# A change to a kernel

A Trainium2 kernel in raw Bass. Each change is traced through the code before it is run; then its result is given, and at the end why.

## The inputs

From the reference program:

~~~python
D_MODEL = 2048
BATCH = 1
SEQ = 256
DEPTH = 2
FFN_HIDDEN = ((8 * D_MODEL + 3 * 256 - 1) // (3 * 256)) * 256
SC_WIDTH = D_MODEL // 2
SC_KERNEL = 3
DN_HEADS = 8
DN_HEAD_DIM = 128
DN_WIDTH = DN_HEADS * DN_HEAD_DIM
DN_CONV = 4
DN_CHUNK = 64
HY_WIDTHS = [SC_WIDTH, SC_WIDTH, SC_WIDTH, 3 * DN_WIDTH, DN_WIDTH, DN_HEADS, DN_HEADS]
HY_COLS = sum(HY_WIDTHS)
NSA_HEADS = 16
NSA_KV_HEADS = 4
NSA_HEAD_DIM = 128
NSA_KV_WIDTH = NSA_KV_HEADS * NSA_HEAD_DIM
CMP_BLOCK = 32
CMP_STRIDE = 16
CMP_HIDDEN = 2 * NSA_HEAD_DIM
SEL_BLOCK = 64
N_SELECT = 16
WINDOW = 512
SEL_Q_BLOCK = 16
WIN_Q_BLOCK = 128
NSA_WIDTHS = [NSA_HEADS * NSA_HEAD_DIM] + [NSA_KV_WIDTH] * 6 + [3 * NSA_HEADS]
NSA_COLS = sum(NSA_WIDTHS)
ATTN_SCALE = NSA_HEAD_DIM ** -0.5
ROPE_THETA = 10000.0
LN_EPS = 1e-5
NORM_EPS = 1e-6
NEG_INF = -1e30
DEEPNORM_ALPHA = (2 * DEPTH) ** 0.25
DEEPNORM_BETA = (8 * DEPTH) ** -0.25
N_EVEN = (DEPTH + 1) // 2
N_ODD = DEPTH // 2
~~~

The reference program's inputs, by name, type and shape:

~~~text
x: float32 [1, 256, 2048]
positions: int32 [1, 256]
ln_mix_g: float32 [2, 2048]
ln_mix_b: float32 [2, 2048]
ln_ffn_g: float32 [2, 2048]
ln_ffn_b: float32 [2, 2048]
ffn_w_in: float32 [2, 2048, 11264]
ffn_w_out: float32 [2, 5632, 2048]
hy_w_in: float32 [1, 2048, 7184]
sc_conv_w: float32 [1, 3, 1024]
dn_conv_w: float32 [1, 4, 3072]
dn_a_log: float32 [1, 8]
dn_dt_bias: float32 [1, 8]
dn_norm_w: float32 [1, 128]
hy_w_out: float32 [1, 2048, 2048]
nsa_w_in: float32 [1, 2048, 5168]
cmp_pos_k: float32 [1, 32, 128]
cmp_w1_k: float32 [1, 4096, 256]
cmp_w2_k: float32 [1, 256, 128]
cmp_pos_v: float32 [1, 32, 128]
cmp_w1_v: float32 [1, 4096, 256]
cmp_w2_v: float32 [1, 256, 128]
nsa_w_out: float32 [1, 2048, 2048]
~~~

## The kernel

This version passes the check below. Parts that the changes do not touch are left out, as marked.

~~~python
from contextlib import ExitStack
import numpy as np
import concourse.bass as bass
from concourse import mybir
F32 = mybir.dt.float32
F32R = mybir.dt.float32r
I32 = mybir.dt.int32
ALU = mybir.AluOpType
ACT = mybir.ActivationFunctionType
AX = mybir.AxisListType
ds = bass.ds
P = 128
D = 2048
KT = D // P
SEQ = 256
NT = SEQ // P
DEPTH = 2
FFN = ((8 * D + 3 * 256 - 1) // (3 * 256)) * 256
FT = FFN // P
CH = 512
# ... lines 21 to 23 left out
NH, NG = 16, 4
HPG = NH // NG
DH = 128
CMPB, STRIDE = 32, 16
NCMP = SEQ // STRIDE - CMPB // STRIDE + 1
NCG = NCMP * NG
CMPH = 2 * DH
# ... lines 31 to 33 left out
SCALE = DH ** -0.5
# ... lines 35 to 41 left out
BLOCKS = (1, 2, 4, 8, 16, 32, 64)
def at(c, i=None, per=0):
    return c if i is None else i * per + c
class Plan:
    def __init__(self):
# ... lines 47 to 55 stand in the diff
            s, c = s + slabs, c + chunks
def trunk(nc, x_in, positions, ln_mix_g, ln_mix_b, ln_ffn_g, ln_ffn_b, ffn_w_in, ffn_w_out,
          hy_w_in, sc_conv_w, dn_conv_w, dn_a_log, dn_dt_bias, dn_norm_w, hy_w_out,
          nsa_w_in, cmp_pos_k, cmp_w1_k, cmp_w2_k, cmp_pos_v, cmp_w1_v, cmp_w2_v, nsa_w_out,
          inv_freq, ln_by_feature, end_positions, out, stop=None):
    plan = Plan()
    S, C = plan.slab, plan.chunk
    ctx = ExitStack()
    with ctx:
# ... lines 65 to 67 left out
        def sb(name, shape, dt=F32, offset=None):
            size = 4 * int(np.prod(shape[1:]))
            if offset is None:
# ... lines 71 to 76 left out
        xt_hi = sb("xt_hi", [P, KT, SEQ], F32R)
        xt_lo = sb("xt_lo", [P, KT, SEQ], F32R)
        x = sb("x", [P, NT, D])
        a_hi = sb("a_hi", [P, 4, SEQ], F32R)
        a_lo = sb("a_lo", [P, 4, SEQ], F32R)
        big_at = place[0]
        big = sb("big", [P, 12288])
        yt = sb("yt", [P, KT, SEQ])
# ... lines 85 to 87 left out
        ones = sb("ones", [P, P])
# ... lines 89 to 99 left out
        sm = sb("sm", [P, 16, 16])
        misc_w = sb("misc_w", [P, 136])
# ... lines 102 to 122 left out
        ba_out = gb_flat[:, 0:SEQ]
# ... lines 124 to 130 left out
        gates_out = ksT[:, 0, 0, :]
# ... lines 132 to 141 left out
        posT = part(2 * CMPB, "p (b l) -> p b l", b=2)
# ... lines 143 to 150 left out
        angle = yt_flat[:, 2048:2240].rearrange("p (a n) -> p a n", a=3)
        turns = yt_flat[:, 2240:2432].rearrange("p (a n) -> p a n", a=3)
# ... lines 153 to 158 left out
        gates = sm[:, 8:14, :].rearrange("p a b -> p (a b)").rearrange("p (t n) -> p t n", t=NT)
        blk_n, blk_w = CMPB * NCG, CMPB * NCG + P - NCG
        blk_at = (gb_at, big_at)
        blk_hi = [sb(f"blk_hi{b}", [P, blk_w], F32R, offset=blk_at[b]) for b in range(2)]
        blk_lo = [sb(f"blk_lo{b}", [P, blk_w], F32R, offset=blk_at[b] + 4 * D) for b in range(2)]
# ... lines 164 to 170 left out
        pair_free = [sem(f"pair_free{n}") for n in range(2)]
        sp_ready = [sem(f"sp_ready{n}") for n in range(4)]
        sp_free = [sem(f"sp_free{n}") for n in range(4)]
        x_in_sem, small_in, nsa_in = sem("x_in_sem"), sem("small_in"), sem("nsa_in")
        gb_in, out_done = sem("gb_in"), sem("out_done")
        consts, pool_chain, x_scaled = sem("consts"), sem("pool_chain"), sem("x_scaled")
        dve, act_done = sem("dve"), sem("act_done")
        var_ready, std_ready, nmr_ready, x_normed = sem("var_ready"), sem("std_ready"), sem("nmr_ready"), sem("x_normed")
        xt_hi_ready, xt_lo_ready = sem("xt_hi_ready"), sem("xt_lo_ready")
# ... lines 180 to 194 left out
        uses([("ba",)])
# ... lines 196 to 214 left out
        uses([("ffn", 0, n) for n in range(2 * FFN // CH)])
        uses([("xT", 2, u) for u in range(8)])
        uses([("gates",), ("kh",), ("kcmp",), ("kcmpT",), ("vh",), ("vcmp",)])
        uses([("kv", b, a) for b in range(2) for a in range(2)])
# ... lines 219 to 225 left out
        uses([("ffn", 1, n) for n in range(2 * FFN // CH)])
        def sp_bank(name):
            return bank[4 + K[name] % 4]
        def wait_sp(eng, name, i=None, per=0):
            eng.wait_ge(sp_ready[K[name] % 4], at(K[name] // 4 + 1, i, per // 4))
# ... lines 231 to 237 stand in the diff
        FP, n_fp = {}, 0
        def hands(names):
            nonlocal n_fp
            for name in names:
# ... lines 242 to 252 left out
        def _(sp):
# ... lines 254 to 261 left out
            def small(name, w):
                lo = w.shape[-1] - P
                slab(S[name], w[:, lo:lo + P].rearrange("(k p) n -> p k n", p=P),
                     lambda v: v.rearrange("p (k n) -> p k n", k=KT))
            def chunk(s, w, col, i=None, per=0):
                for quad in range(4):
                    slab(s + quad, cols(w, quad, col), as_in, i, per)
            def outer(name, w, n):
                with sp.Fori(0, n // 4) as i:
                    for j in range(4):
                        slab(S[name] + j, w[ds(i * 512 + j * P, P), :], lambda v: v, i, 4)
            def ffn(name, layer):
                w = ffn_w_in[layer]
                for j in range(2):
                    chunk(S[name] + 4 * j, w, slice(j * FFN, j * FFN + CH))
                with sp.Fori(0, 5) as i:
                    for n in range(4):
                        chunk(S[name] + 8 + 4 * n, w, ds(i * 2 * CH + (n // 2 + 1) * CH + (n % 2) * FFN, CH), i, 16)
                outer("fout" + name[-1], ffn_w_out[layer], FT)
# ... lines 281 to 289 stand in the diff
            for j in range(2):
                for n, lo in enumerate((SC, 2 * SC, 0)):
                    chunk(S["sc"] + 12 * j + 4 * n, w, slice(lo + j * CH, lo + (j + 1) * CH))
            outer("out0", hy_w_out[0], KT)
# ... lines 294 to 302 stand in the diff
                             lambda v: v.rearrange("p (l n) -> p l n", l=8))
                for n in range(4):
                    chunk(S["kv"] + 4 * n, w, slice(3072 + n * CH, 3072 + (n + 1) * CH))
                for j in range(4):
                    chunk(S["q"] + 4 * j, w, slice(j * CH, (j + 1) * CH))
                outer("out1", nsa_w_out[0], KT)
                ffn("ffn1", 1)
            for n in range(2 * NT):
                sp.wait_ge(out_ready, n + 1)
                rows, col = slice(n // 2 * P, (n // 2 + 1) * P), slice(n % 2 * D // 2, (n % 2 + 1) * D // 2)
# ... lines 313 to 315 left out
        def _(pool):
            def bcast(ap, n):
                return ap.rearrange("(a n) -> a n", a=1).to_broadcast([P, n])
            count = [0]
            def own(ins):
                count[0] += 1
                ins.then_inc(pool_chain, 1)
                pool.wait_ge(pool_chain, count[0])
            def select(ap, pattern, base, mult, fill):
                own(pool.affine_select(out=ap, in_=ap, pattern=pattern, compare_op=ALU.is_ge, fill=fill,
                                       base=base, channel_multiplier=mult))
            own(pool.memset(ident[:, :], 0.0))
            pool.affine_select(out=ident[:, :], in_=ident[:, :], pattern=[[-1, P]], compare_op=ALU.not_equal, fill=1.0,
                               base=0, channel_multiplier=1).then_inc(ident_ready, 1)
            for m, v in ((ones, 1.0), (upper, 1.0), (neg_lower, 0.0), (blk_mask, 0.0)):
                own(pool.memset(m[:, :] if len(m.shape) == 2 else m[:, :, :], v))
            select(upper[:, :], [[1, P]], 0, -1, 0.0)
            select(neg_lower[:, :], [[1, P]], 0, -1, NEG)
            for n, b in enumerate(BLOCKS):
                v = blk_mask[:, n, :].rearrange("p (m a r) -> p m a r", a=2, r=b)[:, :, 1, :]
                own(pool.memset(v, 1.0))
# ... lines 337 to 341 left out
            pool.dma_start(misc_w[:, 0:96], dn_conv_w).then_inc(small_in, 16)
            pool.dma_start(misc_w[:, 96:120], sc_conv_w).then_inc(small_in, 16)
            pool.dma_start(norm_w, bcast(dn_norm_w[0], DH)).then_inc(small_in, 16)
            pool.dma_start(misc_w[:, 120:128], bcast(dn_a_log[0], DNH)).then_inc(small_in, 16)
            pool.dma_start(misc_w[:, 128:136], bcast(dn_dt_bias[0], DNH)).then_inc(small_in, 16)
            def layer_norm(n, g, b):
                pool.wait_ge(gb_free, n + 1)
                if n:
                    pool.wait_ge(x_scaled, NT * n)
                for a, v in enumerate((g, b)):
                    pool.dma_start(gb[:, a, :], bcast(v, D)).then_inc(gb_in, 16)
                pool.dma_start(lnT[:, :, :], ln_by_feature[:, n, :, :]).then_inc(gb_in, 16)
                pool.wait_ge(gb_in, 48 * (n + 1))
                last = 2 * DEPTH - 1 if stop != "l0" else 1
                if n < last:
                    for bk in range(4):
                        wait_sp(pool, ("xT", n + 1, 4 + bk))
                else:
                    return
                for t in range(NT):
# ... lines 362 to 368 stand in the diff
                        own(pool.memset(m[:, t, :], v))
# ... lines 370 to 387 stand in the diff
            return raw[:, h // 2 % RAW_SLOTS, h % 2 * 1024:h % 2 * 1024 + 1024], h % HL_SLOTS
        def outer_src(name):
            return hT if name[0] == "f" else yt
        @block.scalar
        def _(act):
            h_next = [0]
            def halves(count, i=None, per=0):
                for _ in range(count):
                    h = h_next[0]
                    if h >= 2 * total_slabs:
                        return
                    src, slot = half_of(h)
                    if h % 2 == 0:
                        act.wait_ge(slab_in[h // 2 % RAW_SLOTS], at(16 * (h // 2 // RAW_SLOTS + 1), i, 2 * per))
                    if h >= HL_SLOTS:
                        act.wait_ge(half_used, at(h - HL_SLOTS + 1, i, per))
                    act.activation(w_hi[:, slot, :], src, ACT.Copy).then_inc(w_hi_ready, 1)
                    h_next[0] += 1
# ... lines 406 to 409 left out
            def chunk_in(c, i=None, per=0):
                act.wait_ge(half_used, at(chunk_end[c], i, 16 * per))
                return pair(c)
            def split_xt(m):
                for q in range(4):
                    if m == 0:
                        for u in (2 * q, 2 * q + 1):
                            wait_sp(act, ("xT", m, u))
                            ins = act.activation(xt_hi[:, 2 * u:2 * u + 2, :], sp_bank(("xT", m, u))[:, :].rearrange("p (a t) -> p a t", a=2),
                                                 ACT.Copy)
                        ins.then_inc(xt_hi_ready, 1)
                        continue
# ... lines 422 to 427 stand in the diff
                    act.wait_ge(half_used, at(2 * (S[name] + kt) - 6, i, 8))
                    col = kt if i is None else ds(i * 4 + kt, 1)
                    s_ = src[:, col, :]
                    act.activation(a_hi[:, kt % 4, :], s_, ACT.Copy).then_inc(a_hi_ready, 1)
                def quad(kt, i=None):
# ... lines 433 to 439 stand in the diff
            def ln(n, last=False):
                def normalise(t):
# ... lines 442 to 447 stand in the diff
                    act.wait_ge(var_ready, NT * n + t + 1)
                    act.activation(rstd[:, t:t + 1], mv[:, t, 1:2], ACT.Sqrt, bias=eps_ln[:, :]).then_inc(std_ready, 1)
                    if t == 0 and not last:
                        normalise(0)
                if not last:
                    normalise(1)
            def ffn(layer):
                c0, k0 = C[f"ffn{layer}"], K[("ffn", layer, 0)]
                n_sg = layer * (FFN // CH)
                def gate(c, n, i=None):
                    b = chunk_in(c, i, 2)
# ... lines 459 to 462 left out
                    ins.then_inc(pair_free[c % 2], 1)
                def put_hT(k, f, i=None):
                    for a in range(2):
                        act.wait_ge(sp_ready[(k + a) % 4], at((k + a) // 4 + 1, i, 1))
                        col = slice(f + 2 * a, f + 2 * a + 2) if i is None else ds(i * 8 + f + 2 * a, 2)
                        dst = hT[:, col, :]
                        act.activation(dst, bank[4 + (k + a) % 4][:, :].rearrange("p (a t) -> p a t", a=2),
                                       ACT.Copy).then_inc(sp_free[(k + a) % 4], 1)
# ... lines 471 to 481 left out
                for a in range(2):
                    act.wait_ge(sp_free[(k0 + 20 + a) % 4], (k0 + 20 + a) // 4 + 1)
                outer(f"fout{layer}", FT)
            def last_cols(name, n):
# ... lines 486 to 500 stand in the diff
                ins.then_inc(pair_free[c % 2], 1)
            def qkv_turn(i):
                for j in range(2):
                    halves(8, i, 16)
                    c = C["qkv"] + j
                    b = chunk_in(c, i, 1)
                    act.wait_ge(stage_free, at(j + 1, i, 2))
                    for n in range(2):
                        ins = act.activation(conv_in[:, j, 2 * n:2 * n + 2, :],
                                             b[n][:, :].rearrange("p (f t) -> p f t", f=2), ACT.Copy)
                    ins.then_inc(pair_free[c % 2], 1)
            loop_over(3, 16, qkv_turn)
            for j in range(2):
                for n in range(3):
                    halves(8)
                    if n == 0:
                        c = C["sc"] + 3 * j
                        b = chunk_in(c)
                        act.wait_ge(stage_free, 7 + j)
                        for a in range(2):
                            ins = act.activation(conv_in[:, j, 2 * a:2 * a + 2, :],
                                                 b[a][:, :].rearrange("p (f t) -> p f t", f=2), ACT.Copy)
                        ins.then_inc(pair_free[c % 2], 1)
# ... lines 524 to 531 left out
            soft, expA = sm[:, 9, :], misc_w[:, 120:128]
            act.wait_ge(for_act, 1)
            done(act.activation(soft, sm[:, 8, :], ACT.Exp, scale=-1.0))
# ... lines 535 to 538 left out
            done(act.activation(sm[:, 6, :], sm[:, 4, :], ACT.Exp))
            done(act.activation(sm[:, 14, 8:16], sm[:, 14, 8:16], ACT.Exp))
            wait_sp_read(act, ("ba",))
            done(act.activation(sm[:, 2, :].rearrange("p (t h) -> p t h", t=NT), sm[:, 0:2, 0:8], ACT.Sigmoid))
# ... lines 543 to 559 left out
            def put(name, dst, n=512):
                wait_sp(act, name)
                act.activation(dst, sp_bank(name)[:, 0:n].rearrange("p (h d) -> p h d", h=4), ACT.Copy)\
# ... lines 563 to 569 left out
            for t in range(NT):
# ... lines 571 to 579 left out
                for hh in range(2):
                    n_ss += 1
                    act.wait_ge(for_act, n_ss)
                    done(act.activation(sm[:, 11, 4 * hh:4 * hh + 4], sm[:, 10, 4 * hh:4 * hh + 4], ACT.Sqrt,
                                        bias=eps_nm[:, :], scale=1.0 / DH))
# ... lines 585 to 588 left out
            outer("out0", KT)
# ... lines 590 to 592 left out
            ln(1, stop == "l0")
            if stop == "l0":
                return
            def rotary_tables():
                act.wait_ge(for_act, 15)
                for r, n in ((slice(0, P), slice(0, 2)), (slice(0, NCG), slice(2, 3))):
                    m = 2 if n.start == 0 else 1
                    half_n = DH // 2
                    sv = sinb[r] if m == 2 else sinc[r].rearrange("p (t n) -> p t n", t=1)
                    cv = cosb[r] if m == 2 else cosc[r].rearrange("p (t n) -> p t n", t=1)
# ... lines 603 to 623 stand in the diff
                               ACT.Copy).then_inc(sp_free[K[name] % 4], 1)
            for b in range(2):
                if b:
                    halves(3)
                    put_hT(("kh",))
# ... lines 629 to 631 left out
                c = C["w1"] + b
                sums = chunk_in(c)[0][0:NCG, 0:CMPH]
                act.activation(cmp_h[0:NCG], sums, ACT.Gelu_apprx_tanh).then_inc(pair_free[c % 2], 1)
            n_rope = 15
            def rope_stage(c, n):
                b = chunk_in(c)
                act.wait_ge(for_act, n_rope + n)
                for t in range(NT):
                    ins = act.activation(rope_in[:, t, :], b[t][:, :], ACT.Copy)
                ins.then_inc(pair_free[c % 2], 1)
            for n in range(4):
# ... lines 643 to 649 left out
                if n == 1:
                    name = ("vcmp",)
                    wait_sp(act, name)
                    act.activation(vcmp[0:NCMP], sp_bank(name)[0:NCMP, :].rearrange("p (g d) -> p g d", g=NG), ACT.Copy)\
                       .then_inc(sp_free[K[name] % 4], 1)
                c = C["kv"] + n
# ... lines 656 to 658 left out
                b = chunk_in(c)
                for t in range(NT):
                    ins = act.activation(vs[:, n // 2, t, :], b[t][:, :], ACT.Copy)
                ins.then_inc(pair_free[c % 2], 1)
            for j in range(4):
                halves(8)
                rope_stage(C["q"] + j, 2 + j)
            att = n_rope + 6
            for g in range(NG):
                for t in range(NT):
# ... lines 669 to 685 left out
                    act.activation(pT_cmp[0:NCMP], sp_bank(name)[0:NCMP, :], ACT.Copy).then_inc(sp_free[K[name] % 4], 1)
                    for b in range(2):
                        for k in range(t + 1):
                            name = ("pT", g, t, b, k)
                            wait_sp(act, name)
                            act.activation(pT_buf[b][:, k, :], sp_bank(name)[:, :], ACT.Copy).then_inc(sp_free[K[name] % 4], 1)
# ... lines 692 to 700 left out
        def _(dv):
            h_next = [0]
            n_own, n_pe, n_act = [0], [0], [0]
            def own(ins, i=None, per=0):
                n_own[0] += 1
                ins.then_inc(dve, 1)
                dv.wait_ge(dve, at(n_own[0], i, per))
# ... lines 708 to 718 left out
            def halves(count, i=None, per=0):
                for _ in range(count):
                    h = h_next[0]
                    if h >= 2 * total_slabs:
                        return
                    src, slot = half_of(h)
                    dv.wait_ge(w_hi_ready, at(h + 1, i, per))
                    dv.tensor_tensor(w_lo[:, slot, :], src, w_hi[:, slot, :].bitcast(F32), ALU.subtract)\
                      .then_inc(w_lo_ready, 1)
                    h_next[0] += 1
# ... lines 729 to 735 left out
            def chunk_in(c, i=None, per=0):
                dv.wait_ge(half_used, at(chunk_end[c], i, 16 * per))
                return pair(c)
            def chunk_staged(c, i=None, per=0):
                dv.wait_ge(pair_free[c % 2], at(c // 2 + 1, i, per))
# ... lines 741 to 744 left out
            def split_xt(m):
                if m:
                    dv.wait_ge(gb_in, 48 * m)
                for q in range(4):
                    if m == 0:
                        dv.wait_ge(xt_hi_ready, q + 1)
                        for u in (2 * q, 2 * q + 1):
                            v = slice(2 * u, 2 * u + 2)
                            dv.tensor_tensor(xt_lo[:, v, :], sp_bank(("xT", m, u))[:, :].rearrange("p (a t) -> p a t", a=2),
                                             xt_hi[:, v, :].bitcast(F32), ALU.subtract).then_inc(sp_free[K[("xT", m, u)] % 4], 1)
                        mark().then_inc(xt_lo_ready, 1)
                        continue
                    for u in (2 * q, 2 * q + 1):
                        name = ("xT", m, u)
                        wait_sp(dv, name)
                        for a in range(2):
                            kt = 2 * u + a
                            src = sp_bank(name)[:, a * SEQ:(a + 1) * SEQ]
# ... lines 763 to 768 stand in the diff
                      .then_inc(xt_lo_ready, 1)
            def outer(name, n):
                src = outer_src(name)
                def split(kt, i=None):
                    dv.wait_ge(a_hi_ready, at(A0[name] + kt + 1, i, 4))
                    col = kt if i is None else ds(i * 4 + kt, 1)
                    s_ = src[:, col, :]
                    dv.tensor_tensor(a_lo[:, kt % 4, :], s_, a_hi[:, kt % 4, :].bitcast(F32), ALU.subtract)\
                      .then_inc(a_lo_ready, 1)
                def quad(kt, i=None):
# ... lines 779 to 785 stand in the diff
            def ln(n, last=False):
                name = ("out0", "fout0", "out1", "fout1")[n]
                if n:
                    dv.wait_ge(x_scaled, NT * n)
                else:
                    dv.wait_ge(x_in_sem, 16 * NT)
                def add(t):
                    for c in range(4):
                        v = x[:, t, c * CH:(c + 1) * CH]
                        ins = dv.scalar_tensor_tensor(v, v, ALPHA, bank[4 * t + c][:, :], ALU.mult, ALU.add)
                    own(ins)
                def moments(t):
                    for c in range(4):
                        ins = dv.bn_stats(stats[:, t, c, :], x[:, t, c * CH:(c + 1) * CH])
                    own(ins)
                    dv.bn_aggr(mv[:, t, :], stats[:, t, :, :].rearrange("p c s -> p (c s)")).then_inc(var_ready, 1)
                def scale(t):
                    dv.wait_ge(std_ready, NT * n + t + 1)
                    own(dv.reciprocal(rstd[:, t:t + 1], rstd[:, t:t + 1]))
# ... lines 805 to 807 left out
                def result(t):
                    for c in range(2):
                        v, w = x[:, t, c * D // 2:(c + 1) * D // 2], slice(c * D // 2, (c + 1) * D // 2)
                        own(dv.scalar_tensor_tensor(v, v, mv[:, t, 0:1], gb[:, 0, w], ALU.subtract, ALU.mult))
# ... lines 812 to 815 left out
                dv.wait_ge(half_used, 2 * (S[name] + (FT if n % 2 else KT)))
# ... lines 817 to 825 left out
            def ffn(layer):
                c0, k0 = C[f"ffn{layer}"], K[("ffn", layer, 0)]
                n_hid = layer * (FFN // CH)
                def up(c, k, first, i=None):
# ... lines 830 to 834 left out
                    for t in range(NT):
                        ins = dv.tensor_tensor(hid[:, t, :], b[t][:, :], sg[:, t, :], ALU.mult)
                        ins.then_inc(hid_ready if t else pair_free[c % 2], 1)
# ... lines 838 to 845 left out
            dv.memset(sm[:, 15, :], 0.0).then_inc(stage_free, 2)
# ... lines 847 to 872 left out
            for j in range(2):
# ... lines 874 to 881 left out
                ins.then_inc(pair_free[(c + 1) % 2], 1)
                dv.wait_ge(pair_free[(c + 1) % 2], (c + 1) // 2 + 1)
# ... lines 884 to 890 left out
                ins.then_inc(pair_free[(c + 2) % 2], 1)
# ... lines 892 to 894 left out
            wait_sp_read(dv, ("ba",))
# ... lines 896 to 932 left out
            for t in range(NT):
# ... lines 934 to 978 left out
                for hh in range(2):
# ... lines 980 to 991 left out
                    sp_out(dv.tensor_tensor(AT, sp4(("qs", hh)), over(egc[:, heads[hh]], DH), ALU.mult), ("qs", hh))
# ... lines 993 to 995 left out
                for hh in range(2):
# ... lines 997 to 1006 left out
                    own(dv.tensor_tensor(E, AT, AT, ALU.mult))
                    to_act(dv.tensor_reduce(sm[:, 10, 4 * hh:4 * hh + 4], E, AX.X, ALU.add))
                for hh in range(2):
# ... lines 1010 to 1012 left out
                    r = sm[:, 11, 4 * hh:4 * hh + 4]
                    own(dv.reciprocal(r, r))
# ... lines 1015 to 1020 left out
            outer("out0", KT)
            ln(0)
            split_xt(1)
            mark().then_inc(gb_free, 1)
            ffn(0)
            ln(1, stop == "l0")
# ... lines 1027 to 1039 stand in the diff
                for part_ in (TWO_PI_1, TWO_PI_2, TWO_PI_3):
                    own(dv.scalar_tensor_tensor(av, tv, -part_, av, ALU.mult, ALU.add))
                own(dv.tensor_scalar(av, av, PI, -PI, ALU.min, ALU.max))
                ins = dv.scalar_tensor_tensor(tv, av, -1.0, av, ALU.mult, ALU.max)
# ... lines 1044 to 1055 stand in the diff
                        src = kcT[:, b, g, 16 * hf:16 * hf + 16 * NCMP].rearrange("p (n l) -> p l n", l=16)
                        ins = dv.tensor_tensor(blk_sum[:, lo, g * NCMP:(g + 1) * NCMP], src, over(posT[:, b, lo], NCMP), ALU.add)
                own(ins)
            def block_hi(b):
                own(dv.tensor_copy(blk_hi[b][:, 0:blk_n], yt_flat[:, 0:blk_n]))
            def block_lo(b):
# ... lines 1062 to 1071 stand in the diff
            for cv, sv in ((cosb, sinb), (cosc[0:NCG].unsqueeze(1), sinc[0:NCG].unsqueeze(1))):
                own(dv.tensor_copy(cv[:, :, 0:hd], cv[:, :, hd:]))
                own(dv.tensor_scalar(sv[:, :, 0:hd], sv[:, :, hd:], -1.0, None, ALU.mult))
            block_sum(1)
            halves(2)
# ... lines 1077 to 1084 left out
            rows_ = slice(0, NCG)
            ra, rb = rope_a[rows_, 0, 0:DH], rope_b[rows_, 0, 0:DH]
            dv.tensor_tensor(ra, kb[rows_, 0:DH], cosc[rows_], ALU.mult)
            dv.tensor_tensor(rb[:, 0:hd], kb[rows_, hd:DH], sinc[rows_, 0:hd], ALU.mult)
            sp_out(dv.tensor_tensor(rb[:, hd:DH], kb[rows_, 0:hd], sinc[rows_, hd:DH], ALU.mult), name)
            wait_sp_read(dv, name)
            dv.tensor_tensor(ra, ra, rb, ALU.add).then_inc(for_pe, 1)
            def rope(c):
                chunk_staged(c)
                for t in range(NT):
# ... lines 1095 to 1098 left out
                    dv.tensor_tensor(vb[:, :, 0:hd], v[:, :, hd:DH], bc(sinb[:, t, 0:hd], 4), ALU.mult)
                    ins = dv.tensor_tensor(vb[:, :, hd:DH], v[:, :, 0:hd], bc(sinb[:, t, hd:DH], 4), ALU.mult)
# ... lines 1101 to 1121 left out
            wait_sp_read(dv, ("gates",))
# ... lines 1123 to 1176 left out
        def _(pe):
# ... lines 1178 to 1193 left out
            def xT(m):
# ... lines 1195 to 1197 left out
                for u in range(8):
# ... lines 1199 to 1202 left out
                    for a in range(2):
                        for t in range(NT):
                            ins = pe.transpose(b[:, a * SEQ + t * P:a * SEQ + (t + 1) * P],
                                               x[:, t, (2 * u + a) * P:(2 * u + a + 1) * P], ident[:, :])
                    sp_done(ins, name)
            def slab_in_chunk(s, quad, b, by_token, i, per, m=None):
                if m is not None:
                    pe.wait_ge(xt_lo_ready, 4 * m + quad + 1)
                for hf in range(2):
                    h = 2 * (s + quad) + hf
                    pe.wait_ge(w_lo_ready, at(h + 1, i, 2 * per))
                    for kk in range(2):
                        kt = 4 * quad + 2 * hf + kk
                        cols = slice(kk * CH, (kk + 1) * CH)
                        hi, lo = w_hi[:, h % HL_SLOTS, cols], w_lo[:, h % HL_SLOTS, cols]
                        if by_token:
                            for t in range(NT):
                                v = slice(t * P, (t + 1) * P)
                                ins = passes(b[t][:, :], xt_hi[:, kt, v], xt_lo[:, kt, v], hi, lo, kt == 0, kt == KT - 1)
                        else:
                            for f in range(4):
                                v = slice(f * P, (f + 1) * P)
                                ins = passes(b[f // 2][:, f % 2 * SEQ:(f % 2 + 1) * SEQ], hi[:, v], lo[:, v],
                                             xt_hi[:, kt, :], xt_lo[:, kt, :], kt == 0 and f % 2 == 0, kt == KT - 1, True)
# ... lines 1227 to 1229 left out
            def chunk(s, c, by_token, i=None, per=0, between=None, m=None):
                if c >= 2:
                    pe.wait_ge(pair_free[c % 2], at(c // 2, i, per // 2))
                b = pair(c)
                for quad in range(4):
                    ins = slab_in_chunk(s, quad, b, by_token, i, 4 * per, m)
# ... lines 1236 to 1242 stand in the diff
                for hf in range(2):
                    h = 2 * s + hf
# ... lines 1245 to 1252 stand in the diff
                    used(ins)
            def small_T(name, c, src):
                pe.wait_ge(pair_free[c % 2], c // 2 + 1)
                b = sp_use((name,))
                for t in range(NT):
                    ins = pe.transpose(b[:, t * P:(t + 1) * P], src[:, t * P:(t + 1) * P], ident[:, :])
                sp_done(ins, (name,))
            def outer(name, n, layer):
# ... lines 1261 to 1263 left out
                c = chunks_before[name]
                for p in range(2):
                    pe.wait_ge(pair_free[p], (c - p + 1) // 2)
                def tile(kt, tokens, i=None):
                    pe.wait_ge(a_lo_ready, at(A0[name] + kt + 1, i, 4))
                    for hf in range(2):
                        h = 2 * (S[name] + kt) + hf
                        pe.wait_ge(w_lo_ready, at(h + 1, i, 8))
                        for cc in range(2):
                            cols = slice(cc * CH, (cc + 1) * CH)
                            for t in tokens:
                                v = slice(t * P, (t + 1) * P)
                                ins = passes(bank[4 * t + 2 * hf + cc][:, :], a_hi[:, kt % 4, v], a_lo[:, kt % 4, v],
                                             w_hi[:, h % HL_SLOTS, cols], w_lo[:, h % HL_SLOTS, cols],
                                             i is None and kt == 0, i is None and kt == n - 1)
# ... lines 1279 to 1281 left out
                for kt in range(4):
                    tile(kt, range(NT))
                with pe.Fori(0, n // 4 - 2) as i:
                    for kt in range(4, 8):
                        tile(kt, range(NT), i)
                for kt in range(n - 4, n - 2):
                    tile(kt, range(NT))
                for t in range(NT):
                    for kt in range(n - 2, n):
                        ins = tile(kt, range(t, t + 1))
                        if t == 0 and kt == n - 1:
                            ins.then_inc(first_whole, 1)
            def ffn(layer):
                s0, c0 = S[f"ffn{layer}"], C[f"ffn{layer}"]
                n_hid = layer * (FFN // CH)
                def hidden_T(pair_no, n_h, i=None):
                    pe.wait_ge(hid_ready, at(n_h, i, 2))
                    for a in range(2):
                        name = ("ffn", layer, 2 * pair_no + a)
                        b = sp_use(name, i, 4)
                        for f in range(2):
                            for t in range(NT):
                                ins = pe.transpose(b[:, f * SEQ + t * P:f * SEQ + (t + 1) * P],
                                                   hid[:, t, (2 * a + f) * P:(2 * a + f + 1) * P], ident[:, :])
                        sp_done(ins, name)
                for n in range(2):
                    chunk(s0 + 4 * n, c0 + n, True, m=None if n else 2 * layer + 1)
                with pe.Fori(0, 5) as i:
                    for n in range(2):
                        chunk(s0 + 8 + 8 * n, c0 + 2 + 2 * n, True, i, 4, lambda: hidden_T(n, n_hid + n + 1, i))
                        chunk(s0 + 12 + 8 * n, c0 + 3 + 2 * n, True, i, 4)
                hidden_T(10, n_hid + 11)
# ... lines 1314 to 1325 stand in the diff
            for n in range(6):
                chunk(S["sc"] + 4 * n, C["sc"] + n, False)
            handed(("g",))
            b = sp_use(("gc",))
            pe.matmul(b[:, 0:16], upper[:, :], sm[:, 3, :], start=True, stop=True)
            sp_done(pe.matmul(b[:, 16:24], ones[:, :], sm[:, 3, 0:8], start=True, stop=True), ("gc",))
            for u in range(8):
# ... lines 1333 to 1335 left out
                sp_done(pe.matmul(b[:, :], ones[:, :], dn_tile(u % 2).rearrange("p h d -> p (h d)"), start=True, stop=True), name)
            handed(("kn",))
            def transposes(name, srcs, rows=P):
                b = sp_use(name)
                for h, src in enumerate(srcs):
# ... lines 1341 to 1354 left out
            for t in range(NT):
                v = slice(t * P, (t + 1) * P)
                tiles = [[dn_tile(6 * hh + n) for n in range(6)] for hh in range(2)]
                for hh in range(2):
                    _, _, _, T, _, G = tiles[hh]
                    handed(("rows", t, hh))
                    for name, m in (("row", G), ("beta", T)):
                        b = sp_use((name, t, hh))
                        sp_done(pe.matmul(b[:, :], ones[:, :], flat(m), start=True, stop=True), (name, t, hh))
# ... lines 1364 to 1396 left out
                    transposes(("y", t, hh), [tiles[hh][1][:, h, :] for h in range(4)])
            outer("out0", KT, 0)
            xT(1)
            ffn(0)
# ... lines 1401 to 1410 stand in the diff
                b = sp_use(name)
                for k in range(2):
                    ins = pe.transpose(b[:, 64 * k:64 * k + NCG], cmp_h[0:NCG, k * P:(k + 1) * P], ident[0:NCG, 0:NCG])
                sp_done(ins, name)
            def keys_cmp():
# ... lines 1416 to 1418 left out
                for k in range(2):
                    ins = pe.matmul(b[0:NCG, 0:DH], cmp_hT[:, k, 0:NCG], w2[:, 0, k, :], start=k == 0, stop=k == 1)
                sp_done(ins, name)
            def keys_cmp_T():
# ... lines 1423 to 1427 left out
                sp_done(pe.transpose(b[:, 0:NCG], rope_a[0:NCG, 0, 0:DH], ident[0:NCG, 0:NCG]), name)
            def values_cmp():
# ... lines 1430 to 1432 left out
                for g in range(NG):
                    for k in range(2):
                        ins = pe.matmul(b[0:NCMP, g * DH:(g + 1) * DH], cmp_hT[:, k, g * NCMP:(g + 1) * NCMP],
                                        w2[:, 1, k, :], start=k == 0, stop=k == 1)
                sp_done(ins, name)
            for b_ in range(2):
                c = C["w1"] + b_
                pe.wait_ge(pair_free[c % 2], c // 2)
# ... lines 1441 to 1443 left out
                for q in range(8):
                    h = 2 * (S["w1"] + 4 * b_) + q
                    pe.wait_ge(w_lo_ready, h + 1)
                    for ll in range(4):
                        l = 4 * q + ll
                        cols, v = slice(ll * CMPH, (ll + 1) * CMPH), slice(l * NCG, l * NCG + P)
                        ins = passes(b[:, 0:CMPH], blk_hi[b_][:, v], blk_lo[b_][:, v], w_hi[:, h % HL_SLOTS, cols],
# ... lines 1451 to 1479 left out
            for j in range(4):
                chunk(S["q"] + 4 * j, C["q"] + j, True,
                      between=(lambda: turned([("q", 2 * j - 2 + a) for a in range(2)])) if j else None)
# ... lines 1483 to 1565 left out
~~~

## The check

Each version is built for the chip and then run in the instruction-level simulator with its race detector on. The run must end, and the outputs must be finite and agree with the reference within bounds. A version can fail by a data race, a semaphore race, a deadlock, NaN or inf, wrong values, a read of memory that it has not written, or a refusal by the build. The simulator fills memory that was never written with NaN and refuses most reads of bytes that still belong to an earlier tile. The race detector takes semaphore waits and drains, with what follows from them, as order. Queue order serves between TensorE's matmuls and transposes, except in the row-tile case below; on another engine it does not order a compute instruction's write after an earlier compute instruction's read, whatever the distance. It also counts as data races, when nothing orders them, two engines on one PSUM bank and 32-partition quadrant, reads included; two matmuls from different row tiles of one tiling mode into one bank and quadrant; and two Pool instructions in which different Q7 cores both read or both write the same 16 partitions, the cores being counted from each operand's start partition. A wait on an engine's compute instruction covers its earlier compute instructions. Most reads of SBUF or PSUM bytes last written under another tensor's name are refused, padding included.

## Change 1, to the kernel above

~~~diff
--- before.py
+++ after.py
@@ -47,9 +47,9 @@
         self.slab, self.chunk = {}, {}
         s = c = 0
         for name, slabs, chunks in (
-            ("ba", 1, 1), ("z", 8, 2), ("qkv", 24, 6), ("sc", 24, 6), ("out0", 16, 0),
+            ("z0", 4, 1), ("ba", 1, 1), ("z1", 4, 1), ("qkv", 24, 6), ("sc", 24, 6), ("out0", 16, 0),
             ("ffn0", 88, 22), ("fout0", FT, 0),
-            ("gates", 1, 1), ("kcvc", 8, 2), ("w1", 8, 2), ("kv", 16, 4), ("q", 16, 4), ("out1", 16, 0),
+            ("kc", 4, 1), ("gates", 1, 1), ("vc", 4, 1), ("w1", 8, 2), ("kv", 16, 4), ("q", 16, 4), ("out1", 16, 0),
             ("ffn1", 88, 22), ("fout1", FT, 0),
         ):
             self.slab[name], self.chunk[name] = s, c
@@ -231,7 +231,7 @@
         def wait_sp_read(eng, name):
             eng.wait_ge(sp_free[K[name] % 4], K[name] // 4 + 1)
         chunk_end = {}
-        for name, m in (("ba", 0), ("z", 2), ("qkv", 6), ("sc", 6), ("ffn0", 22), ("gates", 0), ("kcvc", 2), ("w1", 2),
+        for name, m in (("ba", 0), ("z0", 1), ("z1", 1), ("qkv", 6), ("sc", 6), ("ffn0", 22), ("gates", 0), ("kc", 1), ("vc", 1), ("w1", 2),
                         ("kv", 4), ("q", 4), ("ffn1", 22)):
             for n in range(m or 1):
                 chunk_end[C[name] + n] = 2 * S[name] + (8 * (n + 1) if m else 2)
@@ -281,9 +281,10 @@
             for t in range(NT):
                 sp.dma_start(x[:, t, :], x_in[0, t * P:(t + 1) * P, :]).then_inc(x_in_sem, 16)
             w = hy_w_in[0]
-            small("ba", w)
             for j in range(2):
-                chunk(S["z"] + 4 * j, w, slice(6144 + j * CH, 6144 + (j + 1) * CH))
+                chunk(S[f"z{j}"], w, slice(6144 + j * CH, 6144 + (j + 1) * CH))
+                if j == 0:
+                    small("ba", w)
             with sp.Fori(0, 3) as i:
                 for j in range(2):
                     chunk(S["qkv"] + 4 * j, w, ds(i * 2 * CH + 3 * SC + j * CH, CH), i, 8)
@@ -294,9 +295,10 @@
             ffn("ffn0", 0)
             if stop != "l0":
                 w = nsa_w_in[0]
-                small("gates", w)
-                for b in range(2):
-                    chunk(S["kcvc"] + 4 * b, w, slice(2048 + b * CH, 2048 + (b + 1) * CH))
+                for b, name in enumerate(("kc", "vc")):
+                    chunk(S[name], w, slice(2048 + b * CH, 2048 + (b + 1) * CH))
+                    if b == 0:
+                        small("gates", w)
                 for b, w1 in enumerate((cmp_w1_k, cmp_w1_v)):
                     for q in range(4):
                         slab(S["w1"] + 4 * b + q, w1[0][q * 1024:(q + 1) * 1024, :].rearrange("(l p) n -> p l n", p=P),
@@ -362,7 +364,6 @@
                     own(pool.tensor_tensor(x[:, t, :], x[:, t, :], gb[:, 0, :], ALU.mult))
                     pool.tensor_tensor(x[:, t, :], x[:, t, :], gb[:, 1, :], ALU.add).then_inc(x_scaled, 1)
             layer_norm(0, ln_mix_g[0], ln_mix_b[0])
-            layer_norm(1, ln_ffn_g[0], ln_ffn_b[0])
             if stop != "l0":
                 for t in range(NT):
                     for m, v, fill in ((neg_cmp, 0.0, NEG), (ok_cmp, 1.0, 0.0)):
@@ -370,18 +371,19 @@
                         select(m[:, t, :], [[-STRIDE, NCMP]], t * P - (CMPB - 1), 1, fill)
                 own(pool.memset(neg_upper, 0.0))
                 select(neg_upper[:, 1, :], [[-1, P]], 0, 1, NEG)
-                pool.wait_ge(xt_lo_ready, 12)
                 for t in range(NT):
-                    pool.dma_start(angle[:, t, 0:1].bitcast(I32), positions[0][t * P:(t + 1) * P].rearrange("(p a) -> p a", a=1)).then_inc(nsa_in, 16)
-                pool.dma_start(angle[0:NCG, 2, 0:1].bitcast(I32), end_positions).then_inc(nsa_in, 16)
-                for a in range(3):
-                    pool.dma_start(turns[:, a, :], bcast(inv_freq, DH // 2)).then_inc(nsa_in, 16)
-                for b, (w, p) in enumerate(((cmp_w2_k, cmp_pos_k), (cmp_w2_v, cmp_pos_v))):
+                    pool.dma_start(misc_w[:, 64 + t:65 + t].bitcast(I32), positions[0][t * P:(t + 1) * P].rearrange("(p a) -> p a", a=1)).then_inc(nsa_in, 16)
+                pool.dma_start(misc_w[0:NCG, 66:67].bitcast(I32), end_positions).then_inc(nsa_in, 16)
+                pool.dma_start(misc_w[:, 0:64], bcast(inv_freq, DH // 2)).then_inc(nsa_in, 16)
+                for b, p in enumerate((cmp_pos_k, cmp_pos_v)):
+                    pool.dma_start(posT[:, b, :], p).then_inc(nsa_in, 16)
+            layer_norm(1, ln_ffn_g[0], ln_ffn_b[0])
+            if stop != "l0":
+                for b, w in enumerate((cmp_w2_k, cmp_w2_v)):
                     pool.dma_start(w2[:, b, :, :], w[0].rearrange("(k p) n -> p k n", p=P)).then_inc(nsa_in, 16)
-                    pool.dma_start(posT[:, b, :], p).then_inc(nsa_in, 16)
                 layer_norm(2, ln_mix_g[1], ln_mix_b[1])
                 layer_norm(3, ln_ffn_g[1], ln_ffn_b[1])
-        total_slabs = S["gates"] if stop == "l0" else S["fout1"] + FT
+        total_slabs = S["kc"] if stop == "l0" else S["fout1"] + FT
         LEAD = 3
         A0 = {"out0": 0, "fout0": KT, "out1": KT + FT, "fout1": 2 * KT + FT}
         def half_of(h):
@@ -422,6 +424,8 @@
                     for u in (2 * q, 2 * q + 1):
                         wait_sp_read(act, ("xT", m, u))
                     act.activation(xt_hi[:, 4 * q:4 * q + 4, :], yt[:, 4 * q:4 * q + 4, :], ACT.Copy).then_inc(xt_hi_ready, 1)
+                    if q < LEAD - 1:
+                        halves(1)
             def outer(name, n):
                 src = outer_src(name)
                 def split(kt, i=None):
@@ -433,7 +437,7 @@
                     for j in range(4):
                         if kt + j + 1 < n:
                             split(kt + j + 1, i)
-                        halves(2, i, 8)
+                        halves(2 if kt + j < n - 2 or i is not None else n - 1 - kt - j, i, 8)
                 split(0)
                 loop_over(n // 4 - 1, 8, lambda i: quad(0, i))
                 quad(n - 4)
@@ -442,6 +446,8 @@
                     act.wait_ge(nmr_ready, NT * n + t + 1)
                     m = 4 if t else 1
                     for c in range(m):
+                        if c == 2:
+                            halves(1)
                         v = x[:, t, c * D // m:(c + 1) * D // m]
                         act.activation(v, v, ACT.Identity, bias=nmr[:, t:t + 1], scale=rstd[:, t:t + 1]).then_inc(x_normed, 1)
                 for t in range(NT):
@@ -486,15 +492,16 @@
                 return sp_bank(name)[:, 0:SEQ].rearrange("p (t m) -> p t m", t=NT)[:, :, P - n:]
             halves(LEAD)
             split_xt(0)
-            halves(2)
-            b = chunk_in(C["ba"])
-            act.activation(ba_out, b[0][:, 0:SEQ], ACT.Copy).then_inc(pair_free[0], 1)
             for j in range(2):
+                if j:
+                    halves(2)
+                    c = C["ba"]
+                    act.activation(ba_out, chunk_in(c)[0][:, 0:SEQ], ACT.Copy).then_inc(pair_free[c % 2], 1)
                 halves(8)
-                if j == 0:
+                if j:
                     wait_sp(act, ("ba",))
                     act.activation(sm[:, 0:NT, :], last_cols(("ba",), 2 * DNH), ACT.Copy).then_inc(sp_free[K[("ba",)] % 4], 1)
-                c = C["z"] + j
+                c = C[f"z{j}"]
                 b = chunk_in(c)
                 for t in range(NT):
                     ins = act.activation(z_tok[:, t, 4 * j:4 * j + 4, :], b[t][:, :].rearrange("p (h d) -> p h d", h=4), ACT.Silu)
@@ -603,21 +610,22 @@
                     act.activation(sv[:, :, half_n:], angle[r, n, :], ACT.Sin)
                     done(act.activation(cv[:, :, half_n:], turns[r, n, :], ACT.Sin, bias=half_pi[r], scale=-1.0))
             split_xt(2)
-            halves(2)
-            c = C["gates"]
-            b = chunk_in(c)
-            act.activation(gates_out, b[0][:, 0:SEQ], ACT.Copy).then_inc(pair_free[c % 2], 1)
-            for n in range(2):
+            for n, kv in enumerate(("kc", "vc")):
+                if n:
+                    halves(2)
+                    c = C["gates"]
+                    act.activation(gates_out, chunk_in(c)[0][:, 0:SEQ], ACT.Copy).then_inc(pair_free[c % 2], 1)
                 halves(8)
-                if n == 0:
+                if n:
                     wait_sp(act, ("gates",))
                     act.activation(gates, last_cols(("gates",), 3 * NH), ACT.Sigmoid).then_inc(sp_free[K[("gates",)] % 4], 1)
-                    rotary_tables()
-                c = C["kcvc"] + n
+                c = C[kv]
                 b = chunk_in(c)
                 for a in range(2):
                     ins = act.activation(kcT[:, n, 2 * a:2 * a + 2, :], b[a][:, :].rearrange("p (f t) -> p f t", f=2), ACT.Copy)
                 ins.then_inc(pair_free[c % 2], 1)
+                if n == 0:
+                    rotary_tables()
             def put_hT(name):
                 wait_sp(act, name)
                 act.activation(cmp_hT[:, :, 0:NCG], sp_bank(name)[:, 0:128].rearrange("p (k n) -> p k n", k=2)[:, :, 0:NCG],
@@ -763,6 +771,8 @@
                             ins = dv.tensor_scalar(yt[:, kt, :], src, lnT[:, 0, kt:kt + 1], lnT[:, 1, kt:kt + 1],
                                                    ALU.mult, ALU.add)
                         ins.then_inc(sp_free[K[name] % 4], 1)
+                    if q < LEAD:
+                        halves(1)
                     dv.wait_ge(xt_hi_ready, 4 * m + q + 1)
                     v = slice(4 * q, 4 * q + 4)
                     dv.tensor_tensor(xt_lo[:, v, :], yt[:, v, :], xt_hi[:, v, :].bitcast(F32), ALU.subtract)\
@@ -779,7 +789,7 @@
                     for j in range(4):
                         if kt + j + 1 < n:
                             split(kt + j + 1, i)
-                        halves(2, i, 8)
+                        halves(2 if kt + j < n - 2 or i is not None else n - 1 - kt - j, i, 8)
                 split(0)
                 loop_over(n // 4 - 1, 8, lambda i: quad(0, i))
                 quad(n - 4)
@@ -1027,13 +1037,13 @@
             if stop == "l0":
                 return
             split_xt(2)
-            halves(2)
-            dv.wait_ge(nsa_in, 16 * 10)
+            halves(3)
+            dv.wait_ge(nsa_in, 16 * 8)
             rows = [(slice(0, P), slice(0, 2)), (slice(0, NCG), slice(2, 3))]
             for r, n in rows:
                 for a in range(n.start, n.stop):
-                    own(dv.tensor_copy(sm[r, 15, a:a + 1], angle[r, a, 0:1].bitcast(I32)))
-                    own(dv.tensor_scalar(angle[r, a, :], turns[r, a, :], sm[r, 15, a:a + 1], None, ALU.mult))
+                    own(dv.tensor_copy(sm[r, 15, a:a + 1], misc_w[r, 64 + a:65 + a].bitcast(I32)))
+                    own(dv.tensor_scalar(angle[r, a, :], misc_w[r, 0:64], sm[r, 15, a:a + 1], None, ALU.mult))
                 av, tv = angle[r, n, :], turns[r, n, :]
                 own(dv.tensor_scalar(tv, av, float(1 / (2 * np.pi)), ROUND, ALU.mult, ALU.add))
                 own(dv.tensor_scalar(tv, tv, ROUND, None, ALU.subtract))
@@ -1044,12 +1054,9 @@
                 if n.start == 0:
                     own(ins)
             to_act(ins)
-            halves(8)
-            for b in range(2):
-                for v in (blk_hi[b], blk_lo[b]):
-                    dv.tensor_scalar(v[:, blk_n:blk_w], ones[:, 0:blk_w - blk_n], 0.0, None, ALU.mult)
+            halves(5)
             def block_sum(b):
-                chunk_staged(C["kcvc"] + b)
+                chunk_staged(C["vc" if b else "kc"])
                 for hf in range(2):
                     lo = slice(16 * hf, 16 * hf + 16)
                     for g in range(NG):
@@ -1062,10 +1069,13 @@
                 dv.tensor_tensor(blk_lo[b][:, 0:blk_n], yt_flat[:, 0:blk_n], blk_hi[b][:, 0:blk_n].bitcast(F32), ALU.subtract)\
                   .then_inc(for_pe, 1)
             dv.wait_ge(x_scaled, 2 * NT)
+            for b in range(2):
+                for v in (blk_hi[b], blk_lo[b]):
+                    dv.tensor_scalar(v[:, blk_n:blk_w], ones[:, 0:blk_w - blk_n], 0.0, None, ALU.mult)
             block_sum(0)
             block_hi(0)
             block_lo(0)
-            halves(8)
+            halves(2 + 8)
             dv.wait_ge(from_act, 16)
             n_from[0] = 16
             hd = DH // 2
@@ -1236,7 +1246,7 @@
                     if quad == 0 and between:
                         between()
                 used(ins)
-            def small(s, c, m):
+            def small(s, c):
                 if c >= 2:
                     pe.wait_ge(pair_free[c % 2], c // 2)
                 b = pair(c)[0]
@@ -1245,8 +1255,6 @@
                     pe.wait_ge(w_lo_ready, h + 1)
                     for kk in range(KT // 2):
                         kt = hf * (KT // 2) + kk
-                        if kt % 4 == 0:
-                            pe.wait_ge(xt_lo_ready, 4 * m + kt // 4 + 1)
                         cols = slice(kk * P, (kk + 1) * P)
                         ins = passes(b[:, 0:SEQ], w_hi[:, h % HL_SLOTS, cols], w_lo[:, h % HL_SLOTS, cols],
                                      xt_hi[:, kt, :], xt_lo[:, kt, :], kt == 0, kt == KT - 1)
@@ -1314,12 +1322,11 @@
                 outer(f"fout{layer}", FT, layer)
             order = {"out0": ("y", 1, 1), "fout0": ("ffn", 0, 21), "out1": ("oT", NG - 1, NT - 1), "fout1": ("ffn", 1, 21)}
             ks_before = {n: range(K[last] + 1) for n, last in order.items()}
-            chunks_before = {"out0": C["ffn0"], "fout0": C["gates"], "out1": C["ffn1"], "fout1": C["fout1"]}
+            chunks_before = {"out0": C["ffn0"], "fout0": C["kc"], "out1": C["ffn1"], "fout1": C["fout1"]}
             xT(0)
-            small(S["ba"], C["ba"], 0)
-            for j in range(2):
-                chunk(S["z"] + 4 * j, C["z"] + j, True,
-                      between=None if j else lambda: small_T("ba", C["ba"], ba_out))
+            chunk(S["z0"], C["z0"], True, m=0)
+            small(S["ba"], C["ba"])
+            chunk(S["z1"], C["z1"], True, between=lambda: small_T("ba", C["ba"], ba_out))
             with pe.Fori(0, 3) as i:
                 for j in range(2):
                     chunk(S["qkv"] + 4 * j, C["qkv"] + j, False, i, 2)
@@ -1401,10 +1408,9 @@
             if stop == "l0":
                 return
             xT(2)
-            small(S["gates"], C["gates"], 2)
-            for n in range(2):
-                chunk(S["kcvc"] + 4 * n, C["kcvc"] + n, False,
-                      between=None if n else lambda: small_T("gates", C["gates"], gates_out))
+            chunk(S["kc"], C["kc"], False, m=2)
+            small(S["gates"], C["gates"])
+            chunk(S["vc"], C["vc"], False, between=lambda: small_T("gates", C["gates"], gates_out))
             n_fpe = n_fp
             def hidden_T(name, c):
                 pe.wait_ge(pair_free[c % 2], c // 2 + 1)
~~~

### Trace

1. Hunks in order.
- Plan: `ba` and `z` become `z0, ba, z1`; `gates` and `kcvc` become `kc, gates, vc`. Slab and chunk numbers move.
- `chunk_end`: the same renaming.
- SP: `small` is issued between the two chunks, twice.
- Pool: masks, positions, `inv_freq` and `posT` loads move ahead of `layer_norm(1)`; positions and `inv_freq` land in `misc_w[:, 0:67]`; `w2` stays after; the `xt_lo_ready` 12 wait goes. `total_slabs` uses `kc`.
- ACT: one half in `normalise`, two in `split_xt`, fewer at the end of `outer`; new order of z0/ba/z1 and kc/rotary/gates/vc.
- DVE: three halves in `split_xt`, fewer in `outer`; rotary reads `misc_w`; `nsa_in` 160 becomes 128; blk padding moves after `x_scaled`.
- PE: `small` loses its `xt_lo_ready` waits; chunk order follows; `chunks_before` uses `kc`.

2. Numbering. Slabs: z0 0..3, ba 4, z1 5..8, qkv 9 as before. Chunks: z0 0, ba 1, z1 2, qkv 3. The later group: sc ends at 15, ffn0 ends at 37, so kc 37, gates 38, vc 39, w1 40, where w1 also stood. SP emits z0, ba, z1 and kc, gates, vc, so slab order matches. No loop start moves.

3. PSUM pairs, first group. z0 uses pair 0 with no wait (`if c >= 2`). ba, c=1, uses pair 1. z1, c=2, waits `pair_free[0]` >= 1, which z0's Silu gives. `small_T` for ba waits `pair_free[1]` >= 1; the ACT copy now increments `pair_free[c % 2]`, index 1. Had `pair_free[0]` stayed there, this would hang; it was changed.

4. PSUM pairs, second group. kc waits `pair_free[1]` >= 18; the odd chunks 1..35 number 18. gates waits `pair_free[0]` >= 19; the even chunks 0..36 number 19. vc waits `pair_free[1]` >= 19, from the kcT copy. `small_T` wants `pair_free[0]` >= 20, from the gates copy, and w1 chunk 40 wants the same 20. Every count agrees.

5. Does `small` read `xt_hi`/`xt_lo` unguarded? `chunk(S["z0"], C["z0"], True, m=0)` waits `xt_lo_ready` 1..4 on PE before it, and kc with `m=2` waits 9..12. DVE raises `xt_lo_ready` after waiting for `xt_hi_ready`, so both halves are covered for the later instructions on the PE queue.

6. Halves at the end of `outer`. In the last quad, `kt + j` = n-4, n-3, n-2, n-1 gives 2, 2, 1, 0: five in place of eight. The lead of 3 means 3 + 2(n-2) = 2n-1 halves before the step n-2, and 2n after it. So every half of the last tile exists. Loop passes have `i is not None` and keep 2.

7. Are the three returned? ACT: `c == 2` occurs only for t=1 (m=4), one half; `split_xt` q=0, 1 add two. DVE: q=0, 1, 2 add three; the m==0 branch continues before that line on both engines, where `halves(LEAD)` serves. `out0`, `fout0` and `out1` are each followed by `ln` and `split_xt`. For `fout1`, 2n is the total, so nothing is owed; with stop "l0" the total is `S["kc"]`, again exact.

8. A cycle in `split_xt`? DVE at q=0 waits for the first half, issued in `normalise(1)`, before ACT's split. At q=1 it waits for the second, issued after ACT's q=0 copy, which needs only `sp_free` of u=0, 1, raised before DVE's q=0 half. At q=2 it needs ACT's q=1, which needs u=2, 3, likewise raised earlier. In `normalise(1)`, ACT's `half_used` wait refers to halves of the finished outer, since DVE's `ln` waits `half_used` to the end of it. No cycle.

9. The kc stretch. ACT: 3 + 8 = 11 halves, kcT copy, rotary, 2, gates copy, 8: total 21. DVE: 3 + 3, rotary arithmetic, `to_act`, 5 (11), kc block sum, 10 (21). ACT's `for_act` 15 is raised before DVE needs the kcT copy, and DVE's halves 6..10 need only ACT's 6..10, before that copy. PE's `small_T` inside vc quad 0 waits for the gates copy, for which ACT needs halves 11, 12 and `half_used` at the end of gates; DVE serves 11 on after `block_lo(0)`, and vc's halves need nothing else. It drains.

10. `nsa_in`: positions 2, end positions 1, `inv_freq` 1, `posT` 2, `w2` 2, in all 8, so 128 is the full sum and no partial value is consumed. `w2` is queued after `layer_norm(1)`, whose printed waits need xT(2), `gb_free` 2 (marked after `split_xt(1)`) and `gb_in`; none needs the rotary code.

11. `misc_w[:, 0:96]` held `dn_conv_w`. Can the new DMA overtake its readers? `layer_norm(0)` waits for xT(1) on `sp_ready`, behind out0 and the norm, long after the convolutions; the later waits cover each engine's earlier instructions. `expA` is columns 120:128, outside 0:67. Column 66 is written and read on `0:NCG` only. The int32 reads use the same bitcast as the writes.

12. `angle` and `turns` lie in `yt`, columns 2048:2432. DVE now writes them first, where a pool DMA had waited `xt_lo_ready` 12. The earlier readers are ACT's `xt_hi` copy and DVE's own `xt_lo` subtraction at q=2. The first is ordered by `xt_hi_ready`. The second is a write after a read on DVE, for which queue order does not serve; but `own(dv.tensor_copy(sm[r, 15, ...]))` waits on a DVE instruction after that read, and so covers it before `angle` is written. `turns` is written after `angle` is read from `misc_w`; no uninitialised read.

13. blk padding: `blk_hi[0]` lies over `gb`. The zeroing used to precede the `x_scaled` wait and now follows it, safer against Pool's reads of `gb`. The following `block_lo` increments `for_pe`, so PE sees the padding. `blk_hi[1]` overlays `big`, whose hT use ended with fout0.

14. `posT`, `neg_cmp`, `ok_cmp` and `neg_upper` are written before ffn0 ends. Their addresses are in left-out lines. hT needs 44 × 256 = 11264 of `big`'s 12288 columns, so a tail of 1024 exists, but the printed lines do not settle the place. `w2` stays late and the `yt` tenants moved away, which fits a `posT` outside both; no printed line shows an overlap.

15. Forecast: the counts, parities and the half lead balance, and no printed line gives a fault. The riskiest new access is DVE's write of `angle` over `yt`, closed by the `own` of the copy into `sm`. The residual doubt is the unseen address of `posT` and the masks, where an overlap would be a data race. A pass is expected.

Verdict before the run: it passes the check (chance of passing: 72 in 100).

### Result

The version passed the check.

## Why change 1 passed

A near version failed with a data race:

~~~text
RaceCondition: Single-core race (core 0)
WRITE(blk_lo0_77) without proper synchronization with prior op READ(gb_59) which is Pool instruction #72, but this WRITE is only synchronized with Pool instructions through #71.
Prior Instruction I-981 :  PL TensorTensor wait:S[pool_chain]>=42 out=[dt.float32@x_54_set+2048:[[4096, 128], [1, 2048]]] in=[dt.float32@x_54_set+2048:[[4096, 128], [1, 2048]], dt.float32@gb_59_set+2048:[[4096, 128], [1, 2048]]] op=AluOpType.add  update:S[x_scaled]++1
[cut]
~~~

From that version to this one:

~~~diff
--- before.py
+++ after.py
@@ -1056,7 +1056,4 @@
             to_act(ins)
             halves(5)
-            for b in range(2):
-                for v in (blk_hi[b], blk_lo[b]):
-                    dv.tensor_scalar(v[:, blk_n:blk_w], ones[:, 0:blk_w - blk_n], 0.0, None, ALU.mult)
             def block_sum(b):
                 chunk_staged(C["vc" if b else "kc"])
@@ -1073,4 +1070,7 @@
                   .then_inc(for_pe, 1)
             dv.wait_ge(x_scaled, 2 * NT)
+            for b in range(2):
+                for v in (blk_hi[b], blk_lo[b]):
+                    dv.tensor_scalar(v[:, blk_n:blk_w], ones[:, 0:blk_w - blk_n], 0.0, None, ALU.mult)
             block_sum(0)
             block_hi(0)
~~~

The easiest place to break was the zeroing of the `blk_hi[b]`/`blk_lo[b]` padding. `blk_at = (gb_at, big_at)` with offset `+ 4 * D` puts `blk_lo[0]` on `gb[:, 1, :]`, which Pool's final add of `layer_norm(1)` reads.

Before the change, Pool ran the mask `own(pool.memset(...))` instructions after that add. Waiting on `pool_chain` covered the add, and the later DMAs carried the order to DVE through `nsa_in`. The change moves the masks ahead of `layer_norm(1)`. Of the DMAs counted by DVE's `nsa_in` wait, only the two for `w2` now follow the add, and issuing them does not show that it finished. The multiply before it is waited for by `own`, which likely explains "only synchronized with Pool instructions through #71".

`dv.wait_ge(x_scaled, 2 * NT)`, 4 increments from two norms, covers the second norm's adds. The near version zeroed the padding before that wait and failed: WRITE(blk_lo0_77) against READ(gb_59) of Pool #72, an add that updates `x_scaled`. Only the position of the loop differs. The deciding rule, that two engines are ordered by semaphore waits and drains and what follows from them, comes from the check; the Trainium skill's overview likewise calls unsynchronised access to the same memory a hazard.

On a chip. No chip run of this version is shown, and a pass in the simulator leaves that open.

The trace in hindsight. Step 13 held the decisive line but undervalued it: "safer against Pool's reads of `gb`". The wait is required, because step 1's moved masks took away the older order. The step also named only `blk_hi[0]` over `gb`; `blk_lo[0]` is there too, at `4 * D`, and is the buffer in the message.

Step 15's "The riskiest new access is DVE's write of `angle` over `yt`" missed this; the near version's run points to the padding. Step 10 counted 8 DMAs rightly, without asking what `nsa_in` still ordered. Its list of the waits of `layer_norm(1)` also leaves out `pool.wait_ge(x_scaled, NT * n)`, which Pool's own adds of the first norm meet.

The other counts recompute: pair waits 18, 19, 19, 20; halves 2n and 21. Step 14 rested on left-out lines; the pass settles its overlap doubt for the simulator only.

To carry over. When instructions that wait on their own completion are moved ahead of a read on their own engine, check which later writes by other engines over those bytes were ordered only through them; a DMA issued after the read does not replace that wait.
